# A change to a kernel

A Trainium2 kernel in raw Bass. Each change is traced through the code before it is run; then its result is given, and at the end why.

## The inputs

From the reference program:

~~~python
D_MODEL = 1024
BATCH = 1
SEQ = 1024
DEPTH = 2
DEC_BATCH = 1
DEC_SEQ = 32
PAST_LEN = 1024
CHUNK = 64
HEAD_DIM = 64
A_HEADS = 8
A_KV = 2
A_GROUP = A_HEADS // A_KV
IDX_HEADS = 4
IDX_DIM = 64
IDX_SCALE = (IDX_DIM ** -0.5) * (IDX_HEADS ** -0.5)
TOPK_MAX = 256
Q_BLOCK = 128
B_HEADS = 4
B_KV = 1
B_GROUP = B_HEADS // B_KV
WINDOW = 128
WIN_CHUNKS = WINDOW // CHUNK
M_HEADS = 4
N_MEM = 256
ROPE_THETA = 10000.0
EPS = 1e-6
A_W = A_HEADS * HEAD_DIM
B_W = B_HEADS * HEAD_DIM
M_W = M_HEADS * HEAD_DIM
MIX_W = A_W + B_W + M_W
IN_WIDTHS = (A_W, A_KV * HEAD_DIM, A_KV * HEAD_DIM, IDX_HEADS * IDX_DIM, IDX_DIM, IDX_HEADS,
             B_W, B_KV * HEAD_DIM, B_KV * HEAD_DIM, M_W, MIX_W)
IN_W = sum(IN_WIDTHS)
kernel_name = "hybrid_stream_dsa_swa_sink_mem_step"
_drawn_inputs = setup_inputs
def setup_inputs(seed: int = 0) -> dict:
    key = jax.random.key(seed)
    ks = jax.random.split(key, 18)
    f32 = jnp.float32
    nrm = lambda k, shape, scale: (jax.random.normal(k, shape, f32) * scale).astype(f32)
    return {
        "x_prompt": nrm(ks[0], (BATCH, SEQ, D_MODEL), 1.0),
        "x_sample": nrm(ks[1], (DEC_BATCH, DEC_SEQ, D_MODEL), 1.0),
        "mem_prompt": nrm(ks[2], (BATCH, N_MEM, D_MODEL), 1.0),
        "cache_a_k": nrm(ks[3], (DEPTH, DEC_BATCH, PAST_LEN, A_KV, HEAD_DIM), 1.0),
        "cache_a_v": nrm(ks[4], (DEPTH, DEC_BATCH, PAST_LEN, A_KV, HEAD_DIM), 1.0),
        "cache_idx_k": nrm(ks[5], (DEPTH, DEC_BATCH, PAST_LEN, IDX_DIM), 1.0),
        "cache_swa_k": nrm(ks[6], (DEPTH, DEC_BATCH, WINDOW, B_KV, HEAD_DIM), 1.0),
        "cache_swa_v": nrm(ks[7], (DEPTH, DEC_BATCH, WINDOW, B_KV, HEAD_DIM), 1.0),
        "cache_mem_k": nrm(ks[8], (DEPTH, DEC_BATCH, N_MEM, M_HEADS, HEAD_DIM), 1.0),
        "cache_mem_v": nrm(ks[9], (DEPTH, DEC_BATCH, N_MEM, M_HEADS, HEAD_DIM), 1.0),
        "g_norm": 1.0 + nrm(ks[10], (DEPTH, D_MODEL), 0.01),
        "w_in": nrm(ks[11], (DEPTH, D_MODEL, IN_W), D_MODEL ** -0.5),
        "sink": nrm(ks[12], (DEPTH, B_HEADS), 0.5),
        "g_mem": 1.0 + nrm(ks[13], (DEPTH, D_MODEL), 0.01),
        "w_mem_kv": nrm(ks[14], (DEPTH, D_MODEL, 2 * M_W), D_MODEL ** -0.5),
        "w_out": nrm(ks[15], (DEPTH, MIX_W, D_MODEL), MIX_W ** -0.5),
        "g_final": 1.0 + nrm(ks[16], (D_MODEL,), 0.01),
    }
def setup_inputs(seed=0):
    import zlib
    import numpy as np
    out = dict(_drawn_inputs(seed))
    spreads = {}
    factors = {'g_norm': 5.248, 'sink': 8.0, 'g_mem': 5.55, 'g_final': 5.716}
    for name, (base, spread) in spreads.items():
        noise = np.random.default_rng([zlib.crc32(name.encode()), seed]).standard_normal(out[name].shape)
        drawn = base * np.exp(spread * noise) if base else spread * noise
        out[name] = __import__('jax').numpy.asarray(drawn.astype(out[name].dtype))
    for name, factor in factors.items():
        out[name] = (out[name] * factor).astype(out[name].dtype)
    return out
~~~

## The kernel

This version passes the check below. Parts that the changes do not touch are left out, as marked.

~~~python
from contextlib import ExitStack
import concourse.bass as bass
from concourse import mybir
ALU = mybir.AluOpType
ACT = mybir.ActivationFunctionType
F32 = mybir.dt.float32
BF16 = mybir.dt.bfloat16
U32 = mybir.dt.uint32
I32 = mybir.dt.int32
AX_X = mybir.AxisListType.X
P = 128
D_MODEL = 1024
KD = D_MODEL // P
SEQ, DEC, PAST, N_MEM, DEPTH = 1024, 32, 1024, 256, 2
CHUNK, HD = 64, 64
NT = SEQ // P
SMP = NT
TILES = NT + 1
NTOK = SEQ + DEC
ROWS = [P] * NT + [DEC]
A_HEADS, A_KV, IDX_HEADS, B_HEADS, M_HEADS = 8, 2, 4, 4, 4
TOPK = min(256, SEQ // 4)
assert TOPK == min(256, (PAST + DEC) // 4)
SM_SCALE = HD ** -0.5
IDX_SCALE = HD ** -0.5 * IDX_HEADS ** -0.5
EPS = 1e-6
NEG = -3.0e38
C_AQ, C_AK, C_AV, C_IQ, C_IK, C_IW, C_BQ, C_BK, C_BV, C_MQ, C_GATE, C_END = (
    0, 512, 640, 768, 1024, 1088, 1092, 1348, 1412, 1476, 1732, 2756)
R_IQ, R_AK, R_IK, R_BQ, R_BK, R_END = 0, 256, 384, 512, 768, 896
NKEYS = [P * (t + 1) for t in range(NT)] + [PAST + DEC]
KEY_OFF = [sum(NKEYS[:t]) for t in range(TILES + 1)]
SEARCHED = [t for t in range(TILES) if NKEYS[t] > TOPK]
NS = len(SEARCHED)
SLOT = [0, 2, 1, 3]
SAMPLE_PARTS = {"KEYS": [(0, 0, 256), (0, 256, 512), (1, 0, 196), (1, 196, 452)],
                "QUERIES": [(0, 0, 256), (0, 256, 512), (1, 0, 256)]}
NORMS = TILES + N_MEM // P
# ... lines 39 to 45 left out
    t, kind, _ = item
# ... lines 47 to 70 left out
    at, early = [[] for _ in range(last[len(ITEMS) - 1] + 1)], []
    for i in range(1, len(ITEMS)):
        units, before = score_steps(i), buffer_of(i)[1]
# ... lines 74 to 80 left out
def attention_steps():
# ... lines 82 to 84 left out
        for i, _ in groups:
# ... lines 86 to 103 left out
        t, kind, kv = ITEMS[q[1]]
# ... lines 105 to 116 left out
    steps, waiting, mixes = [("EXTRA",)] + early, [], []
    for b, groups in enumerate(plan):
        steps += out[b] + masks[b] + [("ADD",) + s[1:] for s in out[b]]
        steps += scores[b]
        for i, g in groups:
            if ITEMS[i][0] == 0 and g == 0:
                steps.append(("DIVIDE", i))
            steps.append(("PT", i, g))
        steps += mixes
        mixes = []
        for s in products(plan[b - 1]) if b else []:
            (mixes if s[0] == "MIX" and s[2] else steps).append(s)
# ... lines 129 to 135 stand in the diff
        if last == "PT" != s[0]:
            order += scores
            scores = []
        if s[0] == "QK" and s[1]:
# ... lines 140 to 144 left out
def buffer_of(i):
    same = [n for n, it in enumerate(ITEMS) if (it[1] == "A") == (ITEMS[i][1] == "A")]
    at = same.index(i)
    return at % 2, same[at - 2] if at >= 2 else None
# ... lines 149 to 155 stand in the diff
        if t:
            steps.append(("KEYS_T", t - 1))
        steps += index[2:3]
        if t >= TILES - CACHE_GROUPS:
            steps.append(("CACHE", t - TILES + CACHE_GROUPS))
# ... lines 161 to 180 left out
def numbered(steps):
    score, turn, att = {}, {}, {}
# ... lines 183 to 195 left out
ITEMS = item_list()
# ... lines 197 to 208 left out
def turn_use(step, q=0):
    return TURN_USE[step + (("q", q),)]
def hybrid_stream_kernel(nc, x_prompt, x_sample, mem_prompt, cache_a_k, cache_a_v, cache_idx_k,
# ... lines 212 to 215 left out
    with ExitStack() as ctx:
        def sb(name, shape, dt=F32):
            return ctx.enter_context(nc.sbuf_tensor(name, shape, dt))
        first_sem = []
        def sem(name):
            s = ctx.enter_context(nc.semaphore(name))
            first_sem.append(s)
            return s
# ... lines 224 to 228 left out
        rope_sb = sb("rope_sb", [P, TILES, 128])
        window_mask = sb("window_mask", [P, 2 * P])
        no_mask = sb("no_mask", [P, 2 * P])
# ... lines 232 to 238 stand in the diff
        hT = sb("hT", [P, KD * NTOK])
        hT_v = hT[:, :].rearrange("p (k n) -> p k n", k=KD)
        prob_a = [hT[:, 4224 * b:4224 * (b + 1)] for b in range(2)]
        w_slot = [sb(f"w_slot{i}", [P, KD, 512]) for i in range(2)]
        query_mem = sb("query_mem", [P, 4 * NTOK])
# ... lines 244 to 257 left out
        bias = sb("bias", [P, KEY_OFF[TILES]])
# ... lines 259 to 263 left out
        x_sb = [g[:, 0:D_MODEL] for g in gate_raw]
# ... lines 265 to 267 left out
        work = sb("work", [P, 7744])
        relu_sb = [work[:, 1056 * b:1056 * (b + 1)] for b in range(2)]
        prob_t = [work[:, 2112 + 512 * b:2624 + 512 * b] for b in range(3)] + [sb("prob_t3", [P, 512])[:, :]]
# ... lines 271 to 276 stand in the diff
        index_relu = [prob_bm[b][:, :] for b in range(2)]
        signs = [work[:, 3648 + 528 * c:4176 + 528 * c].bitcast(BF16) for c in range(len(BY_ACT))]
        cache_k_sb = work[:, 3648:4672].rearrange("p (b n) -> p b n", b=NT)
        cache_i_sb = work[:, 4672:5696].rearrange("p (b n) -> p b n", b=NT)
# ... lines 281 to 288 left out
        sink_arg = [sb(f"sink_arg{b}", [P, B_HEADS]) for b in range(2)]
        inv_sum = [sb(f"inv_sum{b}", [P, 32]) for b in range(2)]
        inv_turned = [[sb(f"inv_turned{b}_{bm}", [P, 32]) for bm in range(2)] for b in range(2)]
        norm_sb = sb("norm_sb", [P, KD, P])
        top = [sb(f"top{b}", [P, 8]) for b in range(4)]
        neg_top = [sb(f"neg_top{b}", [P, 4]) for b in range(4)]
        found, bit, trial, flips, kept = (sb(n, [P, NS], U32) for n in ("found", "bit", "trial", "flips", "kept"))
        count, quota, margin, least, need = (sb(n, [P, NS]) for n in ("count", "quota", "margin", "least", "need"))
# ... lines 297 to 302 stand in the diff
        x_loaded = [sem(f"x_loaded{b}") for b in range(2)]
# ... lines 304 to 306 left out
        w_loaded = [sem(f"w_loaded{i}") for i in range(2)]
# ... lines 308 to 310 left out
        square_done = sem("square_done")
        mean_done = sem("mean_done")
        rstd_done = sem("rstd_done")
        x_normed = sem("x_normed")
# ... lines 315 to 351 left out
        def scores_taken(eng, step):
            u = SCORE_USE[step]
            eng.wait_ge(score_free[u % 2], u // 2 + 1)
        def turn_made(eng, step, q=0):
            eng.wait_ge(turn_full, turn_use(step, q) + 1)
        def turn_taken(eng, step, q=0):
            g = turn_use(step, q)
            eng.wait_ge(turn_free[g % 2], g // 2 + 1)
        def probs_written(eng, i, j):
            eng.wait_ge(prob_done, QK_DONE.index((i, j)) + 1)
# ... lines 362 to 375 left out
        def x_rows(t, layer=DEPTH):
            if layer == 0:
                return x_prompt[0, t * P:(t + 1) * P, :] if t < SMP else x_sample[0]
            return x_dram[t * P:t * P + ROWS[t], :]
        def x_parts(t, layer=DEPTH):
            if t < SMP:
                return [(x_sb[t % 2][:, :], x_rows(t, layer))]
            return [(x_sb[t % 2][DEC * j:DEC * (j + 1), 0:256], x_rows(t, layer)[:, 256 * j:256 * (j + 1)])
                    for j in range(4)]
        def rope_rows(ops, eng, x, w, heads, r, t, seq, before, done):
# ... lines 386 to 390 left out
            ops.tensor_tensor(w[:, :, 0:half], x[:, :, half:HD], table(HD, HD + half), ALU.mult).then_inc(seq, 1)
            ops.tensor_tensor(w[:, :, half:HD], x[:, :, 0:half], table(HD + half, 2 * HD), ALU.mult
                              ).then_inc(seq, 1)
            eng.wait_ge(seq, before + 2)
# ... lines 395 to 407 stand in the diff
                nc.gpsimd.memset(half_neg[:, :], -0.5)
                nc.gpsimd.memset(no_mask[:, :], 0.0)
                nc.gpsimd.memset(one[:, :], 1.0)
                nc.gpsimd.memset(iw[:, :, :], 0.0)
                nc.gpsimd.memset(sumsq[:, :], 1.0)
                nc.gpsimd.memset(count[:, :], 0.0)
                for b in range(2):
                    nc.gpsimd.memset(inv_sum[b][:, :], 0.0)
                for i, t in enumerate(SEARCHED):
                    nc.gpsimd.memset(quota[:, i:i + 1], float(2 * TOPK - NKEYS[t]) if t in BY_ACT else float(TOPK))
                nc.gpsimd.memset(window_mask[:, :], 0.0).then_inc(start_made, 1)
                pool.wait_ge(start_made, 2)
                nc.gpsimd.affine_select(out=ident[:, :], in_=ident[:, :], compare_op=ALU.not_equal, fill=1.0,
                                        base=0, pattern=[[-1, P]], channel_multiplier=1).then_inc(start_made, 1)
                pool.wait_ge(start_made, 3)
                nc.gpsimd.memset(window_mask[0:CHUNK, 2 * P - CHUNK:], NEG).then_inc(start_made, 1)
# ... lines 424 to 429 stand in the diff
                def _(sp):
                    def w_cols(slot, c0, c1):
                        sp.dma_start(w_slot[slot][:, :, 0:c1 - c0],
# ... lines 433 to 457 stand in the diff
                        sp.dma_start(cache_i_sb[:, :, HD * c:HD * (c + 1)],
                                     cache_idx_k[layer, 0].rearrange("(b p) d -> p b d", p=P)
                                     ).then_inc(cache_loaded, 16)
                        sp.dma_start(cache_w_sb[:, HD * c:HD * (c + 1)],
                                     cache_swa_k[layer, 0].rearrange("p h d -> p (h d)")).then_inc(cache_loaded, 16)
                    sp.dma_start(cache_m_sb, cache_mem_k[layer, 0].rearrange(rows, p=P)).then_inc(cache_loaded, 16)
                    def kv_store(t):
# ... lines 465 to 469 left out
                        at = slice(t * P, (t + 1) * P) if t < SMP else slice(0, DEC)
                        sp.dma_start(a_k[layer, 0, at].rearrange(flat), k[0:r, R_AK:R_AK + P]).then_inc(done, 16)
                        sp.dma_start(a_v[layer, 0, at].rearrange(flat), a_v_sb[0:r, t if t < SMP else NT + 8, :]
                                     ).then_inc(done, 16)
                        sp.dma_start(i_k[layer, 0, at], k[0:r, R_IK:R_IK + HD]).then_inc(done, 16)
                        if t >= NT - 1:
                            b_k, b_v = (p_swa_k, p_swa_v) if t < SMP else (s_swa_k, s_swa_v)
                            at = slice(0, P) if t < SMP else slice(P - DEC, P)
                            sp.dma_start(b_k[layer, 0, at].rearrange(flat), k[0:r, R_BK:R_BK + HD]).then_inc(done, 16)
                            sp.dma_start(b_v[layer, 0, at].rearrange(flat),
                                         b_v_sb[0:r, t if t < SMP else NT + 1, :]).then_inc(done, 16)
# ... lines 481 to 499 left out
                    sp.dma_start(s_swa_k[layer, 0, 0:P - DEC], cache_swa_k[layer, 0, DEC:P]).then_inc(mem_stored, 16)
                    sp.dma_start(s_swa_v[layer, 0, 0:P - DEC], cache_swa_v[layer, 0, DEC:P]).then_inc(mem_stored, 16)
# ... lines 502 to 537 left out
                    def tile_load(t):
                        if t < 2:
                            for b in range(2):
                                sp.wait_ge(gate_stored[b], 16 * sum(gate_stores(f) for f in range(b, KD, 2)))
# ... lines 542 to 544 left out
                        for tile, rows in x_parts(t, layer):
                            sp.dma_start(tile, rows).then_inc(x_loaded[t % 2], 16)
# ... lines 547 to 549 left out
                    def norm_turn(t, bm):
# ... lines 551 to 558 left out
                        for u in range(2):
                            src = rows[4 * u:4 * u + 4, :].rearrange("(a k) q -> a k q", a=1)
                            sp.dma_start(norm_sb[HD * u:HD * (u + 1), 4 * bm:4 * bm + 4, 0:r],
                                         src.broadcast_to([HD, 4, r])).then_inc(norm_loaded[bm], 16)
# ... lines 563 to 570 left out
                    for t in range(1, TILES):
                        norm_turn(t, 1)
                        norm_turn(t, 0)
# ... lines 574 to 580 stand in the diff
                    sp.wait_ge(mem_stored, 16 * 6)
                @block.tensor
                def _(pe):
# ... lines 584 to 588 left out
                    def turn(step, q, blocks, pitch=P):
                        g = turn_use(step, q)
                        if g >= 2:
                            pe.wait_ge(turn_free[g % 2], g // 2)
                        flat = turn_ps[g % 2].rearrange("p k n -> p (k n)")
                        for i, src in enumerate(blocks):
                            r, c = src.shape[0], src.shape[1]
                            last = nc.tensor.transpose(flat[0:c, pitch * i:pitch * i + r], src, ident[0:r, 0:r])
                        last.then_inc(turn_full, 1)
# ... lines 598 to 604 left out
                    def project(out, cols, lhs, w, done=None):
                        for k in range(KD):
                            last = nc.tensor.matmul(out[:, 0:cols], lhs(k), w[:, k, 0:cols],
                                                    start=(k == 0), stop=(k == KD - 1))
                        return last
                    for step in STEPS:
                        kind = step[0]
# ... lines 612 to 620 stand in the diff
                                pe.wait_ge(cache_loaded, 16 * 6)
                            if c < 4:
# ... lines 623 to 629 left out
                        elif kind == "MEM":
# ... lines 631 to 634 left out
                            out, lhs = score_buffer(step), lambda k: memhT[:, k, m * P:(m + 1) * P]
# ... lines 636 to 640 left out
                        elif kind == "MEM_T":
                            m = step[1]
                            scores_taken(pe, ("MEM", m))
                            turn(step, 0, [mem_k_sb[m][:, P * j:P * (j + 1)] for j in range(2)])
                        elif kind in ("KEYS", "QUERIES"):
                            t = step[1]
# ... lines 647 to 663 stand in the diff
                            f = step[1]
                            if f == 0:
# ... lines 666 to 672 stand in the diff
                            for c, o in enumerate(gate_banks(f)):
                                for k in range(KD):
                                    last = nc.tensor.matmul(o, w[:, k, :], hT_v[:, k, THIRD * c:THIRD * (c + 1)],
                                                            start=(k == 0), stop=(k == KD - 1))
# ... lines 677 to 803 left out
                def _(act):
# ... lines 805 to 813 left out
                    for step in scalar_order(STEPS):
                        kind = step[0]
                        if kind == "COUNT":
                            counted += 1
                            act.wait_ge(trial_ready, counted)
                            for c, t in enumerate(BY_ACT):
                                r, i = ROWS[t], SEARCHED.index(t)
                                ins = nc.scalar.activation(signs[c][0:r, 0:NKEYS[t]], bias[0:r, KEY_OFF[t]:KEY_OFF[t + 1]],
                                                           ACT.Sign, bias=neg_trial[0:r, i:i + 1],
                                                           accum_out=count[0:r, i:i + 1])
                            ins.then_inc(act_counted, 1)
# ... lines 825 to 833 stand in the diff
                            c = step[1]
                            bank, free = turned(step)
                            if c < 4:
                                dst = akT if c < 2 else ikT
                                dst = dst[:, SEQ + 512 * (c % 2):SEQ + 512 * (c % 2 + 1)].rearrange("p (g n) -> p g n", g=4)
# ... lines 839 to 841 left out
                            else:
                                ins = nc.scalar.copy(bkT[:, SEQ:SEQ + P], bank[:, 0, :])
                            ins.then_inc(free, 1)
                        elif kind == "MEM":
# ... lines 846 to 852 stand in the diff
                        elif kind == "MEM_T":
# ... lines 854 to 859 stand in the diff
                            ps, free = scores(step)
# ... lines 861 to 864 left out
                            def put(dst, c0, c1):
                                if t == SMP:
                                    slot, at = (0, c0 - C_AK) if c1 <= C_IK else (1, c0 - C_IK)
# ... lines 868 to 870 left out
                                c0, c1 = (c0 - C_AK, c1 - C_AK) if c1 <= C_IK else (c0 + second, c1 + second)
# ... lines 872 to 933 left out
                        elif kind == "QK":
# ... lines 935 to 940 left out
                            act.wait_ge(neg_top_done, QK_DONE.index((i, j)) + 1)
                            if what == "A":
                                pair = j // chunks_of(i)
                                for u in range(A_KV):
                                    head, neg = 2 * u + pair, neg_b[0:r, 2 * pair + u:2 * pair + u + 1]
                                    p, col = prob[0:r, 1056 * head:1056 * head + NKEYS[t]], sum_cols(i, head)
                                    ins = nc.scalar.activation(p, p, ACT.Exp, bias=neg, scale=SM_SCALE,
                                                               accum_out=sums[t % 2][0:r, col:col + 1])
# ... lines 949 to 953 left out
                            for slot in range(4):
                                at, col = slice(256 * slot, 256 * slot + w), sum_cols(i, slot)
                                ins = nc.scalar.activation(prob[0:r, at], prob[0:r, at],
                                                           ACT.Exp, bias=neg_b[0:r, slot:slot + 1], scale=SM_SCALE,
                                                           accum_out=sums[t % 2][0:r, col:col + 1])
# ... lines 959 to 967 left out
                @block.gpsimd
                def _(pool):
                    for step in STEPS:
                        kind = step[0]
# ... lines 972 to 990 stand in the diff
                            pool.wait_ge(gate_loaded[t % 2], 16 * (t // 2 + 1))
                            pool.wait_ge(norm_loaded[bm], 32 * t)
                            nc.gpsimd.tensor_tensor(gate_sb[t % 2][:, k, 0:r], gate_sb[t % 2][:, k, 0:r],
                                                    norm_sb[:, k, 0:r], ALU.mult).then_inc(gate_scaled[bm], 1)
                @block.vector
                def _(dve):
# ... lines 997 to 1062 left out
                    def search_step(i, before, base, per_step):
# ... lines 1064 to 1072 left out
                        for c, t in enumerate(SEARCHED):
                            if t not in BY_ACT:
                                linked(nc.vector.tensor_scalar(tie_a[0:ROWS[t], 0:NKEYS[t]], scored(c),
                                                               value[0:ROWS[t], c:c + 1], None, ALU.is_ge, ALU.add,
                                                               accum_out=count[0:ROWS[t], c:c + 1]))
# ... lines 1078 to 1085 left out
                    for step in STEPS:
                        kind = step[0]
# ... lines 1088 to 1101 stand in the diff
                                       memhT[:, 4 * q:4 * q + 4, (n - TILES) * P:(n - TILES + 1) * P])
                                g = gamma[:, int(n >= TILES), 4 * q:4 * q + 4].rearrange("p (k a) -> p k a", a=1)
                                nc.vector.tensor_tensor(dst, bank[:, :, 0:r], g.broadcast_to([P, 4, r]), ALU.mult
                                                        ).then_inc(free, 1)
# ... lines 1106 to 1111 stand in the diff
                            rope_rows(nc.vector, dve, x, w, R_END // HD, r, t, dve_seq, order.n, rope_done)
                            order.n += 3
                            w, w_abs, w_neg, w_sign = (a[0:r, t, :] for a in (iw, iw_abs, iw_neg, iw_sign))
                            link(nc.vector.tensor_scalar(w_neg, w, -IDX_SCALE, None, ALU.mult))
# ... lines 1116 to 1144 left out
                        elif kind == "TOPK":
                            for b in range(2):
                                dve.wait_ge(kv_stored[b], 16 * kv_dmas(b, TILES))
                            for t in range(TILES):
                                if t not in SEARCHED:
                                    s = bias[:, KEY_OFF[t]:KEY_OFF[t + 1]]
# ... lines 1151 to 1156 stand in the diff
                            i, j = step[1:]
                            t, what, g = ITEMS[i]
                            r = ROWS[t]
                            prob, top_b, neg_b = item_buffers(i)
                            ps, free = scores(step)
                            if j == 0 and buffer_of(i)[1] is not None:
                                probs_turned(dve, buffer_of(i)[1])
                            if what == "A":
                                pair, c = j // chunks_of(i), j % chunks_of(i)
                                n, k0, at, top_at = NKEYS[t], KEY_OFF[t], 512 * c, 2 * pair
                                w = min(512, n - at)
# ... lines 1168 to 1177 left out
                                if n > 1024:
                                    at, c = 1024, 0
# ... lines 1180 to 1187 left out
                                nc.vector.tensor_scalar(neg_b[0:r, top_at:top_at + 2],
                                                        top_b[0:r, 4 * c + top_at:4 * c + top_at + 2], -SM_SCALE, None,
                                                        ALU.mult).then_inc(neg_top_done, 1)
# ... lines 1191 to 1194 left out
                            for slot in range(4):
                                at = slice(256 * slot, 256 * slot + w)
                                ins = nc.vector.tensor_tensor_reduce(
                                    prob[0:r, at], ps[0:r, at], mask, 1.0, -3.4e38, ALU.add, ALU.max,
                                    top_b[0:r, slot:slot + 1])
# ... lines 1200 to 1209 stand in the diff
                                                        ).then_inc(neg_top_done, 1)
                        elif kind == "EXTRA":
                            ps, free = scores(step)
                            signal(nc.vector.tensor_copy(extra_sb[:, :, :], ps[0:DEC, :].rearrange(
                                "p (g n) -> p g n", g=2)[:, :, 0:4 * DEC]), free, SCORE_USE[step] // 2 + 1)
                        elif kind == "SCALE":
# ... lines 1216 to 1225 left out
                            at = slice(8 * bm, 8 * bm + 8)
                            link(nc.vector.reciprocal(inv_sum[b][0:r, at], sums[b][0:r, at]))
                            signal(nc.vector.transpose(inv_turned[b][bm][0:r, :], inv_sum[b][0:r, :]), inv_made[bm], t)
                        elif kind == "DIVIDE":
                            i = step[1]
                            t, what, _ = ITEMS[i]
# ... lines 1232 to 1234 left out
                            if what == "B":
                                for u in range(2):
                                    at = slice(cols[2 * u], cols[2 * u] + 2)
# ... lines 1238 to 1240 left out
                            for u in range(2):
                                at = slice(cols[2 * u], cols[2 * u] + 2)
                                ins = nc.vector.reciprocal(inv_sum[t][0:r, at], sums[t][0:r, at])
                            link(ins)
                            for slot in range(4):
                                at = (1056 if what == "A" else 256) * slot
# ... lines 1247 to 1258 left out
                        elif kind == "MIX":
# ... lines 1260 to 1262 left out
                            dve.wait_ge(pv_done, ATT_GROUP[(i, len(groups_of(ITEMS[i])) - 1)] + 1)
# ... lines 1264 to 1272 left out
                            nc.vector.tensor_tensor(mixed_t[b][:, k, 0:r], (out_bm_ps if bm else out_a_ps)[:, :, 0:r],
                                                    gate_sb[b][:, k, 0:r], ALU.mult
                                                    ).then_inc(mixed_bm if bm else mixed_a, 1)
                        elif kind == "ADD":
# ... lines 1277 to 1283 stand in the diff
                                                        ALU.add).then_inc(free, 1)
                                continue
                            nc.vector.tensor_tensor(x_sb[t % 2][0:r, cols], ps[0:r, 0:512], x_sb[t % 2][0:r, cols],
                                                    ALU.add).then_inc(free, 1)
# ... lines 1288 to 1294 left out
        with nc.Block() as block:
            @block.sync
            def _(sp):
                sp.dma_start(g_final_sb, g_final.rearrange("(a n) -> a n", a=1).broadcast_to([P, D_MODEL])
                             ).then_inc(params_loaded, 16)
                for t in range(TILES):
                    sp.dma_start(last_x[t][0:ROWS[t], :], x_rows(t)).then_inc(last_loaded[t], 16)
                for t in range(TILES):
                    sp.wait_ge(x_added, t + 1)
                    dst = y_prompt[0, t * P:(t + 1) * P, :] if t < SMP else y_sample[0]
                    sp.dma_start(dst, last_x[t][0:ROWS[t], :]).then_inc(x_stored[t % 2], 16)
                for b in range(2):
                    sp.wait_ge(x_stored[b], 16 * len(range(b, TILES, 2)))
            @block.scalar
            def _(act):
                for t in range(TILES):
                    r = ROWS[t]
                    act.wait_ge(last_loaded[t], 16)
                    if t:
                        act.wait_ge(square_done, t)
                    nc.scalar.activation(square_out[0:r, :], last_x[t][0:r, :], ACT.Square,
                                         accum_out=sumsq[0:r, t:t + 1]).then_inc(square_done, 1)
            @block.gpsimd
            def _(pool):
                for t in range(TILES):
                    r = ROWS[t]
                    pool.wait_ge(square_done, t + 1)
                    nc.gpsimd.tensor_scalar(meansq[0:r, t:t + 1], sumsq[0:r, t:t + 1], 1.0 / D_MODEL, EPS,
                                            ALU.mult, ALU.add).then_inc(mean_done, 1)
                    pool.wait_ge(mean_done, t + 1)
                    nc.gpsimd.tensor_tensor(rstd[0:r, t:t + 1], meansq[0:r, t:t + 1], half_neg[0:r, 0:1],
                                            ALU.pow).then_inc(rstd_done, 1)
            @block.vector
            def _(dve):
                dve.wait_ge(params_loaded, 16)
                for t in range(TILES):
                    r = ROWS[t]
                    dve.wait_ge(rstd_done, t + 1)
                    nc.vector.scalar_tensor_tensor(out=last_x[t][0:r, :], in0=last_x[t][0:r, :],
                                                   scalar=rstd[0:r, t:t + 1], in1=g_final_sb[0:r, :],
                                                   op0=ALU.mult, op1=ALU.mult).then_inc(x_added, 1)
# ... lines 1336 to 1371 left out
~~~

## The check

Each version is built for the chip and then run in the instruction-level simulator with its race detector on. The run must end, and the outputs must be finite and agree with the reference within bounds. A version can fail by a data race, a semaphore race, a deadlock, NaN or inf, wrong values, a read of memory that it has not written, or a refusal by the build. The simulator fills memory that was never written with NaN and refuses most reads of bytes that still belong to an earlier tile. The race detector takes semaphore waits and drains, with what follows from them, as order. Queue order serves between TensorE's matmuls and transposes, except in the row-tile case below; on another engine it does not order a compute instruction's write after an earlier compute instruction's read, whatever the distance. It also counts as data races, when nothing orders them, two engines on one PSUM bank and 32-partition quadrant, reads included; two matmuls from different row tiles of one tiling mode into one bank and quadrant; and two Pool instructions in which different Q7 cores both read or both write the same 16 partitions, the cores being counted from each operand's start partition. A wait on an engine's compute instruction covers its earlier compute instructions. Most reads of SBUF or PSUM bytes last written under another tensor's name are refused, padding included.

## Change 1, to the kernel above

~~~diff
--- before.py
+++ after.py
@@ -129,7 +129,7 @@
         steps += waiting
         waiting = [d for q in scores[b] for d in divisors(q)]
     steps += mixes + waiting + products(plan[-1])
-    return steps + [s for t, c in ((NT - 1, 1), (SMP, 0)) for s in (("OUT", t, c), ("ADD", t, c))]
+    return steps + [("HEAD", 0), ("HEAD", 1)] + [s for t, c in ((NT - 1, 1), (SMP, 0)) for s in (("OUT", t, c), ("ADD", t, c))]
 def scalar_order(steps):
     order, scores, last = [], [], None
     for s in steps:
@@ -149,7 +149,7 @@
 def index_steps(t):
     return [("INDEX", t, hp, c) for hp in range(IDX_HEADS // 2) for c in range(-(-NKEYS[t] // 512))]
 def plan():
-    steps = [("SQUARE", 0), ("SQUARE", 1), ("NORM", 0), ("NORM", 1)]
+    steps = [("NORM", 0), ("NORM", 1)]
     for t in range(TILES):
         index = index_steps(t - 2) if t - 2 in SEARCHED else []
         steps += [("SQUARE", t + 2), ("KEYS", t)] + index[0:1] + [("NORM", t + 2)] + index[1:2]
@@ -232,7 +232,7 @@
         half_neg = sb("half_neg", [P, 16])
         one = sb("one", [P, 1])
         gamma = sb("gamma", [P, 2, KD])
-        sink_sb = sb("sink_sb", [P, B_HEADS])
+        sinks = [sb(f"sink_sb{b}", [P, B_HEADS]) for b in range(DEPTH)]
         sumsq = sb("sumsq", [P, 16])
         meansq = sb("meansq", [P, 16])
         rstd = sb("rstd", [P, 16])
@@ -271,6 +271,9 @@
         gate_sb = [work[:, 3648 + 1024 * b:4672 + 1024 * b].rearrange("p (k n) -> p k n", k=KD) for b in range(2)]
         mixed_t = [work[:, 5696 + 1024 * b:6720 + 1024 * b].rearrange("p (k n) -> p k n", k=KD) for b in range(2)]
         raw = [work[:, R_END * b:R_END * (b + 1)] for b in range(2)]
+        head_x = [work[:, D_MODEL * n:D_MODEL * (n + 1)] for n in range(2)]
+        head_w = bias[:, 0:KD * 512].rearrange("p (k n) -> p k n", k=KD)
+        head_square = bias[:, KD * 512:KD * 512 + 512].bitcast(BF16)
         raw_turned = work[:, 2112:2112 + R_END]
         query_raw = [work[:, 2112 + 768 * b:2880 + 768 * b] for b in range(2)]
         query_turned = work[:, 5696:6208]
@@ -297,6 +300,13 @@
         neg_trial = sb("neg_trial", [P, NS])
         start_made = sem("start_made")
         rope_loaded = sem("rope_loaded")
+        head_params = [sem(f"head_params{b}") for b in range(DEPTH)]
+        head_loaded = [[sem(f"head_loaded{b}_{n}") for n in range(2)] for b in range(DEPTH)]
+        head_w_loaded = [[sem(f"head_w_loaded{b}_{i}") for i in range(2)] for b in range(DEPTH)]
+        head_squared = sem("head_squared")
+        head_mean = sem("head_mean")
+        head_rstd = sem("head_rstd")
+        head_normed = sem("head_normed")
         last_loaded = [sem(f"last_loaded{t}") for t in range(TILES)]
         first_sem.clear()
         params_loaded = sem("params_loaded")
@@ -395,13 +405,54 @@
             ops.tensor_tensor(x, x, table(0, HD), ALU.mult).then_inc(seq, 1)
             eng.wait_ge(seq, before + 3)
             ops.tensor_tensor(x, x, w, ALU.add).then_inc(done, 1)
+        def head_loads(sp, layer):
+            for n in range(2):
+                sp.dma_start(head_x[n], x_rows(n, layer)).then_inc(head_loaded[layer][n], 16)
+        def gamma_loads(sp, layer):
+            with nc.allow_non_contiguous_dma("per-feature scales, one per partition"):
+                for i, scales in enumerate((g_norm, g_mem)):
+                    sp.dma_start(gamma[:, i, :], scales[layer].rearrange("(k p) -> p k", p=P)
+                                 ).then_inc(head_params[layer], 16)
+        def sink_loads(sp, layer):
+            for h in range(B_HEADS):
+                sp.dma_start(sinks[layer][:, SLOT[h]:SLOT[h] + 1],
+                             sink[layer, h:h + 1].rearrange("(a n) -> a n", a=1).broadcast_to([P, 1])
+                             ).then_inc(head_params[layer], 16)
+        def head_cols(sp, layer, i, dst):
+            c0, c1 = ((C_AK, C_IK), (C_IK, C_MQ))[i]
+            sp.dma_start(dst[:, :, 0:c1 - c0], w_in[layer, :, c0:c1].rearrange("(k p) n -> p k n", p=P)
+                         ).then_inc(head_w_loaded[layer][i], 16)
+        def head_squares(act, layer, n):
+            act.wait_ge(head_loaded[layer][n], 16)
+            if 2 * layer + n:
+                act.wait_ge(head_squared, 2 * layer + n)
+            nc.scalar.activation(head_square, head_x[n], ACT.Square, accum_out=sumsq[:, n:n + 1]
+                                 ).then_inc(head_squared, 1)
+        def head_rstds(pool, layer, n):
+            at = 2 * layer + n + 1
+            pool.wait_ge(head_squared, at)
+            nc.gpsimd.tensor_scalar(meansq[:, n:n + 1], sumsq[:, n:n + 1], 1.0 / D_MODEL, EPS, ALU.mult, ALU.add
+                                    ).then_inc(head_mean, 1)
+            pool.wait_ge(head_mean, at)
+            nc.gpsimd.tensor_tensor(rstd[:, n:n + 1], meansq[:, n:n + 1], half_neg[:, 0:1], ALU.pow
+                                    ).then_inc(head_rstd, 1)
+        def head_scales(dve, layer, n):
+            dve.wait_ge(head_rstd, 2 * layer + n + 1)
+            nc.vector.tensor_scalar(head_x[n], head_x[n], rstd[:, n:n + 1], None, ALU.mult).then_inc(head_normed, 1)
         with nc.Block() as block:
             @block.sync
             def _(sp):
-                sp.dma_start(rope_sb[:, 0:NT, :], rope_table[0:SEQ, :].rearrange("(t p) c -> p t c", p=P)
-                             ).then_inc(rope_loaded, 16)
-                sp.dma_start(rope_sb[0:DEC, SMP, :], rope_table[SEQ:NTOK, :]).then_inc(rope_loaded, 16)
-                sp.wait_ge(rope_loaded, 32)
+                head_loads(sp, 0)
+                gamma_loads(sp, 0)
+                head_cols(sp, 0, 0, w_slot[0])
+            @block.scalar
+            def _(act):
+                for n in range(2):
+                    head_squares(act, 0, n)
+            @block.vector
+            def _(dve):
+                for n in range(2):
+                    head_scales(dve, 0, n)
             @block.gpsimd
             def _(pool):
                 nc.gpsimd.memset(ident[:, :], 0.0).then_inc(start_made, 1)
@@ -424,6 +475,8 @@
                 pool.wait_ge(start_made, 4)
                 nc.gpsimd.memset(window_mask[CHUNK:P, 0:CHUNK], NEG).then_inc(start_made, 1)
                 pool.wait_ge(start_made, 5)
+                for n in range(2):
+                    head_rstds(pool, 0, n)
         for layer in range(DEPTH):
             with nc.Block() as block:
                 @block.sync
@@ -433,25 +486,20 @@
                                      w_in[layer, :, c0:c1].rearrange("(k p) n -> p k n", p=P)
                                      ).then_inc(w_loaded[slot], 16)
                     def x_load(n):
-                        if n >= 2:
+                        if n >= 4:
                             turn_made(sp, ("NORM", n - 2), 1)
                         src = x_rows(n, layer) if n < TILES else mem_prompt[0, (n - TILES) * P:(n - TILES + 1) * P, :]
                         sp.dma_start(x_sb[n % 2][0:norm_rows(n), :], src).then_inc(x_loaded[n % 2], 16)
-                    with nc.allow_non_contiguous_dma("per-feature scales, one per partition"):
-                        sp.dma_start(gamma[:, 0, :], g_norm[layer].rearrange("(k p) -> p k", p=P)
-                                     ).then_inc(params_loaded, 16)
-                        sp.dma_start(gamma[:, 1, :], g_mem[layer].rearrange("(k p) -> p k", p=P)
-                                     ).then_inc(params_loaded, 16)
-                    x_load(0)
-                    x_load(1)
-                    for h in range(B_HEADS):
-                        sp.dma_start(sink_sb[:, SLOT[h]:SLOT[h] + 1],
-                                     sink[layer, h:h + 1].rearrange("(a n) -> a n", a=1).broadcast_to([P, 1])
-                                     ).then_inc(params_loaded, 16)
-                    w_cols(0, C_AK, C_IK)
-                    w_cols(1, C_IK, C_MQ)
                     x_load(2)
                     x_load(3)
+                    if layer == 0:
+                        head_cols(sp, 0, 1, w_slot[1])
+                        sp.dma_start(rope_sb[:, 0:NT, :], rope_table[0:SEQ, :].rearrange("(t p) c -> p t c", p=P)
+                                     ).then_inc(rope_loaded, 16)
+                        sp.dma_start(rope_sb[0:DEC, SMP, :], rope_table[SEQ:NTOK, :]).then_inc(rope_loaded, 16)
+                        sink_loads(sp, 0)
+                    else:
+                        w_cols(0, C_AK, C_IK)
                     rows = "(b p) h d -> p b (h d)"
                     sp.dma_start(cache_k_sb, cache_a_k[layer, 0].rearrange(rows, p=P)).then_inc(cache_loaded, 16)
                     for c in range(2):
@@ -574,7 +622,16 @@
                         x_store(t - 1)
                         if t + 1 < TILES:
                             tile_load(t + 1)
+                        if t == NT - 1 and layer + 1 < DEPTH:
+                            scores_taken(sp, ("QK", ITEMS.index((SMP, "A", 0)), 0))
+                            head_loads(sp, layer + 1)
+                            turn_taken(sp, ("NORM", NORMS - 1), 1)
+                            gamma_loads(sp, layer + 1)
+                            sink_loads(sp, layer + 1)
+                            head_cols(sp, layer + 1, 0, head_w)
                     x_store(SMP)
+                    if layer + 1 < DEPTH:
+                        head_cols(sp, layer + 1, 1, w_slot[1])
                     for b in range(2):
                         sp.wait_ge(x_stored[b], 16 * sum(len(x_parts(t)) for t in range(b, TILES, 2)))
                         sp.wait_ge(kv_stored[b], 16 * kv_dmas(b, TILES))
@@ -612,9 +669,13 @@
                         if kind == "NORM":
                             n = step[1]
                             r = norm_rows(n)
-                            pe.wait_ge(x_normed, n + 1)
+                            if n >= 2:
+                                pe.wait_ge(x_normed, n - 1)
+                            else:
+                                pe.wait_ge(head_normed, 2 * layer + n + 1)
+                            x = x_sb[n % 2] if n >= 2 else head_x[n]
                             for q in range(2):
-                                turn(step, q, [x_sb[n % 2][0:r, P * k:P * (k + 1)] for k in range(4 * q, 4 * q + 4)])
+                                turn(step, q, [x[0:r, P * k:P * (k + 1)] for k in range(4 * q, 4 * q + 4)])
                         elif kind == "CACHE":
                             c = step[1]
                             if c == 0:
@@ -647,17 +708,22 @@
                             r, stage = ROWS[t], ("KEYS", "QUERIES").index(kind)
                             for q in range(2):
                                 turn_taken(pe, ("NORM", t), q)
-                            pe.wait_ge(w_loaded[0], 16 * (stage + 1))
+                            w0 = head_w if layer and kind == "KEYS" and t < 4 else w_slot[0]
+                            if stage or w0 is w_slot[0] and layer:
+                                pe.wait_ge(w_loaded[0], 16 * (stage + min(layer, 1)))
+                            else:
+                                pe.wait_ge(head_w_loaded[layer][0], 16)
+                            w1_loaded = (w_loaded[1], 16 * stage) if stage else (head_w_loaded[layer][1], 16)
                             out = score_buffer(step)
                             lhs = lambda k: hT_v[:, k, t * P:t * P + r]
                             if t == SMP:
-                                pe.wait_ge(w_loaded[1], 16 * (stage + 1))
+                                pe.wait_ge(*w1_loaded)
                                 project_sample(out, lhs, [lambda k, s=s, c0=c0, c1=c1: w_slot[s][:, k, c0:c1]
                                                           for s, c0, c1 in SAMPLE_PARTS[kind]]
                                                ).then_inc(score_full, 1)
                                 continue
-                            project(out[0:r, 0:512], 512, lhs, w_slot[0])
-                            pe.wait_ge(w_loaded[1], 16 * (stage + 1))
+                            project(out[0:r, 0:512], 512, lhs, w0)
+                            pe.wait_ge(*w1_loaded)
                             cols = (C_MQ - C_IK, C_GATE - C_MQ)[stage]
                             project(out[0:r, 512:1024], cols, lhs, w_slot[1]).then_inc(score_full, 1)
                         elif kind == "GATE":
@@ -666,7 +732,7 @@
                                 pe.wait_ge(gate_w0_loaded, 16)
                             else:
                                 for b in range(1 if f < 4 else 2):
-                                    pe.wait_ge(w_loaded[b], 16 * 3)
+                                    pe.wait_ge(w_loaded[b], 16 * (3 if layer and b == 0 else 2))
                             score_buffer(step)
                             at = P * (f % 4)
                             w = w_slot[f // 4][:, :, at:at + P] if f else gate_w0
@@ -825,9 +891,9 @@
                         elif kind == "SQUARE":
                             n = step[1]
                             r = norm_rows(n)
-                            act.wait_ge(x_loaded[n % 2], 16 * (n // 2 + 1))
-                            if n:
-                                act.wait_ge(square_done, n)
+                            act.wait_ge(x_loaded[n % 2], 16 * (n // 2))
+                            if n > 2:
+                                act.wait_ge(square_done, n - 2)
                             nc.scalar.activation(square_out[0:r, :], x_sb[n % 2][0:r, :], ACT.Square,
                                                  accum_out=sumsq[0:r, n:n + 1]).then_inc(square_done, 1)
                         elif kind == "CACHE":
@@ -846,7 +912,7 @@
                             m = step[1]
                             ps, free = scores(step)
                             if m == 0:
-                                act.wait_ge(square_done, NORMS)
+                                act.wait_ge(square_done, NORMS - 2)
                             nc.scalar.copy(mem_k_sb[m], ps[:, 0:256])
                             ins = nc.scalar.copy(mv_sb[:, 0, m, :], ps[:, 256:512])
                             ins.then_inc(free, 1)
@@ -854,6 +920,8 @@
                             m = step[1]
                             bank, free = turned(step)
                             nc.scalar.copy(mkT[:, 0, :, m * P:(m + 1) * P], bank[:, 0:2, :]).then_inc(free, 1)
+                        elif kind == "HEAD" and layer + 1 < DEPTH:
+                            head_squares(act, layer + 1, step[1])
                         elif kind == "KEYS":
                             t = step[1]
                             r, b = ROWS[t], t % 2
@@ -972,19 +1040,23 @@
                         if kind == "SQUARE":
                             n = step[1]
                             r = norm_rows(n)
-                            pool.wait_ge(square_done, n + 1)
+                            pool.wait_ge(square_done, n - 1)
                             nc.gpsimd.tensor_scalar(meansq[0:r, n:n + 1], sumsq[0:r, n:n + 1], 1.0 / D_MODEL, EPS,
                                                     ALU.mult, ALU.add).then_inc(mean_done, 1)
-                            pool.wait_ge(mean_done, n + 1)
+                            pool.wait_ge(mean_done, n - 1)
                             nc.gpsimd.tensor_tensor(rstd[0:r, n:n + 1], meansq[0:r, n:n + 1], half_neg[0:r, 0:1],
                                                     ALU.pow).then_inc(rstd_done, 1)
                         elif kind == "QUERIES":
                             t = step[1]
                             r = ROWS[t]
+                            if layer == 0 and t == 0:
+                                pool.wait_ge(rope_loaded, 32)
                             scores_taken(pool, ("QUERIES", t))
                             q = query_raw[t % 2][0:r, 0:512].rearrange("p (h d) -> p h d", d=HD)
                             w = query_turned[0:r, :].rearrange("p (h d) -> p h d", d=HD)
                             rope_rows(nc.gpsimd, pool, q, w, A_HEADS, r, t, pool_seq, 3 * t, query_roped)
+                        elif kind == "HEAD" and layer + 1 < DEPTH:
+                            head_rstds(pool, layer + 1, step[1])
                         elif kind == "GATE_SCALE":
                             t, bm = step[1:]
                             r, k = ROWS[t], slice(4 * bm, 4 * bm + 4)
@@ -1088,14 +1160,14 @@
                         if kind == "SQUARE":
                             n = step[1]
                             r = norm_rows(n)
-                            dve.wait_ge(rstd_done, n + 1)
+                            dve.wait_ge(rstd_done, n - 1)
                             nc.vector.tensor_scalar(x_sb[n % 2][0:r, :], x_sb[n % 2][0:r, :], rstd[0:r, n:n + 1], None,
                                                     ALU.mult).then_inc(x_normed, 1)
                         elif kind == "NORM":
                             n = step[1]
                             r = norm_rows(n)
                             if n == 0:
-                                dve.wait_ge(params_loaded, 16 * (2 + B_HEADS))
+                                dve.wait_ge(head_params[layer], 16 * (2 if layer == 0 else 2 + B_HEADS))
                             for q in range(2):
                                 bank, free = turned(step, q)
                                 dst = (hT_v[:, 4 * q:4 * q + 4, n * P:n * P + r] if n < TILES else
@@ -1106,6 +1178,8 @@
                         elif kind == "ROPE":
                             t = step[1]
                             r = ROWS[t]
+                            if layer == 0 and t == 0:
+                                dve.wait_ge(rope_loaded, 32)
                             scores_taken(dve, ("KEYS", t))
                             x = raw[t % 2][0:r, :].rearrange("p (h d) -> p h d", d=HD)
                             w = raw_turned[0:r, :].rearrange("p (h d) -> p h d", d=HD)
@@ -1151,6 +1225,8 @@
                                     link(nc.vector.memset(s, 0.0))
                                     link(nc.vector.memset(s[0:CHUNK, NKEYS[t] - CHUNK:], NEG))
                             top_k()
+                        elif kind == "HEAD" and layer + 1 < DEPTH:
+                            head_scales(dve, layer + 1, step[1])
                         elif kind == "MASK":
                             mask_part(*step[1:])
                         elif kind == "QK":
@@ -1200,10 +1276,10 @@
                             signal(ins, free, SCORE_USE[step] // 2 + 1)
                             if what == "B":
                                 link(nc.vector.scalar_tensor_tensor(out=top_b[0:r, 0:4], in0=top_b[0:r, 0:4],
-                                                                    scalar=SM_SCALE, in1=sink_sb[0:r, :],
+                                                                    scalar=SM_SCALE, in1=sinks[layer][0:r, :],
                                                                     op0=ALU.mult, op1=ALU.max))
                                 link(nc.vector.tensor_scalar(neg_b[0:r, :], top_b[0:r, 0:4], -1.0, None, ALU.mult))
-                                nc.vector.tensor_tensor(sink_arg[t % 2][0:r, :], sink_sb[0:r, :], neg_b[0:r, :], ALU.add
+                                nc.vector.tensor_tensor(sink_arg[t % 2][0:r, :], sinks[layer][0:r, :], neg_b[0:r, :], ALU.add
                                                         ).then_inc(neg_top_done, 1)
                             else:
                                 nc.vector.tensor_scalar(neg_b[0:r, :], top_b[0:r, 0:4], -SM_SCALE, None, ALU.mult
@@ -1277,7 +1353,7 @@
                             t, c = step[1:]
                             r, cols = ROWS[t], slice(512 * c, 512 * (c + 1))
                             ps, free = scores(("OUT", t, c))
-                            loads = len(range(t % 2, NORMS, 2)) + t // 2 + len(x_parts(t))
+                            loads = len(range(t % 2, NORMS, 2)) - 1 + t // 2 + len(x_parts(t))
                             dve.wait_ge(x_loaded[t % 2], 16 * loads)
                             if t == SMP:
                                 nc.vector.tensor_tensor(x_sb[t % 2][:, 0:256], ps[:, 0:256], x_sb[t % 2][:, 0:256],
~~~

### Trace

1. Hunks in order.
- `attention_steps` ends with `("HEAD", 0), ("HEAD", 1)` before the last two OUT/ADD pairs.
- `plan()` drops `SQUARE 0` and `SQUARE 1`.
- `sink_sb` becomes `sinks[0..1]`.
- `head_x` is `work[0:2048]`, `head_w` is `bias[0:4096]`, and `head_square` is `bias[4096:4608]` as BF16.
- New semaphores: `head_params`, `head_loaded`, `head_w_loaded`, `head_squared`, `head_mean`, `head_rstd`, `head_normed`.
- Helper functions are added. The first block gains scalar and vector bodies, and Pool gains `head_rstds`.
- Layer SP drops the gamma, x 0/1 and (layer 0) first weight loads. Layer 1's are prefetched late in layer 0.
- PE waits are renumbered for NORM, KEYS and GATE. Scalar, Pool and Vector counts shift by two. HEAD branches are added. `rope_loaded` waits move to the consumers. Sink reads are renamed. The ADD load count drops by one.

2. Shapes and sizes. `KEY_OFF[8]` = 128 * 36 = 4608 and `KEY_OFF[9]` = 5664. `head_w` takes 8 * 512 = 4096 floats. `head_square` takes 512 floats, which is 1024 BF16 elements and matches `head_x[n]` of width 1024. All of it ends at 4608, so the sample's bias at 4608..5664 is untouched. `head_x` ends at 2048, below `prob_t` at 2112. The only growth is one [128, 4] tensor, so no space sum is needed.

3. First block, semaphore values. SP loads `head_x[0]` and `head_x[1]`, each on its own semaphore. ScalarE waits `head_loaded[0][0]` >= 16 and squares into `head_square`. For n = 1 it waits `head_squared` >= 1. Pool waits `head_squared` 1 then 2, `head_mean` 1 then 2, and increments `head_rstd`. Vector waits 1, 2. In layer 1 the numbers are 3, 4. These semaphores are created before `first_sem.clear()`, so the list of per-layer semaphores does not hold them. The counts agree.

4. Which earlier accesses touch the bytes used in step 3? `head_squares` writes `accum_out=sumsq[:, n:n + 1]`. The same first block still contains, on Pool, `nc.gpsimd.memset(sumsq[:, :], 1.0)`. It covers columns 0 and 1 too. Before the change, no ScalarE instruction ran in that block, and the layer blocks came later. Now ScalarE's first action is `act.wait_ge(head_loaded[layer][n], 16)`, which only the SP DMA increments. That DMA waits for nothing from Pool. For n = 1 the extra wait is on ScalarE's own `head_squared`. `start_made` is waited only by Pool in the printed lines.

5. Does Pool's order help from the other side? The memset precedes `head_rstds` in Pool's program, and `head_rstds` waits `head_squared`, but that orders the read of `sumsq` after the square, not the memset before it. Two engines write `sumsq[:, 0:1]` with no semaphore path in either direction. The Trainium skill's architecture page says engines run in parallel and synchronize only through semaphores. This is a write-write data race on every schedule. If the memset lands second, column 0 becomes 1.0 and rstd is wrong.

6. Other operands of that block. `half_neg` is set by Pool, and Pool waits `start_made` up to 5 before `head_rstds`, which covers it. `meansq` and `rstd` are written and read through `head_mean` and `head_rstd`. `head_scales` works in place on SBUF with a [P, 1] scalar, which is legal.

7. Gamma and sinks in layer 0. `gamma_loads(sp, 0)` issues two DMAs, 32 increments of `head_params[0]`, with no wait before the block ends. `sink_loads(sp, 0)` in the next block adds four DMAs, 64 increments, to the same semaphore. Vector waits `16 * (2 if layer == 0 ...)` = 32. Can sink increments meet this wait? The printed SP lines place no wait on `head_params` between the two, and the DMA page says completion is not FIFO per issuing engine. So it is a second fault, a semaphore race, unless the end of the Block drains DMAs. The printed lines do not show that.

8. Who waits for the sinks in layer 0? The total would be 96, and no changed line waits for 96 on `head_params[0]`. An unchanged line cannot name this new semaphore. Vector's `in1=sinks[layer][0:r, :]` in QK for "B" therefore has no completion wait of its own. Layer 1 waits 96 on its own semaphore and is sound.

9. x loads. The first load on each parity now brings tile 2 or 3. For n = 2, `16 * (n // 2)` = 16; for n = 10 - 1 = 9, it is 64, after loads 3, 5, 7, 9. `square_done` waits n - 2, Pool and Vector wait n - 1, and PE waits n - 1: at n = 2 the latter are 1. With NORMS = 11 the last counts are 9. `x_load(n)` for n = 4 waits on NORM 2. The counts agree.

10. Weights in layer 1. KEYS 0..3 read `head_w`. The first INDEX step is for tile 2, placed at loop t = 4 after `("KEYS", 4)`, so the bias writes it causes follow KEYS 3 on PE. KEYS 4 onward waits `w_loaded[0]` 16, QUERIES 32 and GATE 48. For layer 0 these are the head semaphore, 16 and 32. For slot 1, QUERIES waits 16 and GATE 32 in both layers. The values are consistent.

11. Reuse of `head_x` in layer 1. `raw[0]` is `work[0:896]`, inside `head_x[0]`. KEYS 0 evacuation follows matmuls that follow NORM 0's transposes. `raw[1]` at 896..1792 overlaps both tiles, and KEYS 1 follows NORM 1. This closes.

12. Prefetch in layer 0. SP waits for the first sample "A" QK release before loading over `work` and `bias`. Whether every earlier tile's bias and work use precedes it depends on `item_list` and `mask_part`, which are left out, so this stays unjudged.

13. Weighing. The overlap of Pool's `sumsq` memset with ScalarE's `accum_out` is met first, in the opening block, and no wait orders it on any schedule. The shared `head_params[0]` count comes later, at NORM 0 of layer 0, and the sink read, without a wait of its own, later still. The forecast is a data race reported on `sumsq`.

Verdict before the run: it fails with a data race (chance of passing: 4 in 100).

### Result

The version failed with a data race.

~~~text
RaceCondition: Single-core race (core 0)
WRITE(sumsq) without proper synchronization with prior op WRITE(sumsq) which is Pool instruction #10, but this WRITE is only synchronized with Pool instructions through #4.
Prior Instruction I-77 :  PL Memset out=[dt.float32@sumsq_set:[[16, 128], [1, 16]]] mode=Const constant=1065353216 
Current Instruction I-60 : ACT Activation wait:S[head_loaded0_0]>=16 out=[dt.bfloat16@bias_set+8192:[[11328, 128], [1, 1024]], dt.float32@sumsq_set:[[16, 128], [1, 1]]] in=[dt.float32@work_set:[[7744, 128], [1, 1024]], 0, 1, 0] func=ActivationFunctionType.Square  update:S[head_squared]++1
~~~

## Trying a fix

Step 4: Pool #10 is I-77, the `sumsq` memset; I-60 is the first `head_squares`, ordered only through Pool #4. ScalarE needs `start_made` at 2, whose memset follows I-77. Steps 7 and 8 name the same slip on `head_params[0]`: NORM 0 must count all 96.

~~~diff
--- before.py
+++ after.py
@@ -448,4 +448,5 @@
             @block.scalar
             def _(act):
+                act.wait_ge(start_made, 2)
                 for n in range(2):
                     head_squares(act, 0, n)
@@ -1168,5 +1169,5 @@
                             r = norm_rows(n)
                             if n == 0:
-                                dve.wait_ge(head_params[layer], 16 * (2 if layer == 0 else 2 + B_HEADS))
+                                dve.wait_ge(head_params[layer], 16 * (2 + B_HEADS))
                             for q in range(2):
                                 bank, free = turned(step, q)
~~~

The `window_mask` memset that brings `start_made` to 2 follows the `sumsq` memset on Pool, and the third increment follows Pool's own wait for 2, so the new wait is safe. Waiting for 96 covers gamma and sinks before any QK. The sink DMAs sit behind no wait of SP, so no deadlock arises. What remains is the late prefetch over `work` and `bias`, which rests on left-out lines; a pass is likely. Chance of passing: 77 in 100.

The patched version passed the check.

The patched version was not run on a chip. The patch cures the fault: a counted Pool increment now stands between memset and square. It orders more than the reported race needs, since ScalarE also waits for the memsets after `sumsq`, and NORM 0 of layer 0 waits for the sinks. "NORM 0 must count all 96" is too strong: a separate sink semaphore waited before QK would serve. No run tested that hunk alone.

## Why change 1 failed

The deciding rule is the Trainium skill's architecture page: engines synchronize only through semaphores, and unsynchronised access to one memory is a real hazard. In the kernel before the change the opening block had no ScalarE body, and the squares ran in the layer block after it.

On a chip a late memset would put 1.0 over the sum and spoil rstd. A load usually takes longer than small memsets, so damage is likely rare (not run).

The trace in hindsight. Steps 4 and 5 decided it, and they hold.

Steps 7 and 8 named two more weak points, a wait for 32 on a semaphore that reaches 96, and layer 0 sink reads without a wait of their own. The message shows neither. Step 7's reasoning fits the rule for a wait for at least a count: nothing printed orders the sink increments after that wait or after the gamma increments it counts. The patched version waits for all 96, so no run tells whether the check would have reported either. Step 7 rested partly on what a Block's end does to DMAs in flight. Step 12 left the prefetch open on left-out lines, and step 10 took the `bias` writers unseen. The later pass shows only that the checker found no fault in either in the patched version.

To carry over. When work is hoisted into a setup block that also initialises memory on another engine, check every buffer the hoisted instructions read or write, `accum_out` included, against that block's initialising writes, and look for a path of semaphore waits, direct or through other engines, from the initialising write to the new access.
